# A change to a kernel

A Trainium2 kernel in Tile for eight cores. Each change is traced through the code before it is run; then its result is given, and at the end why.

## The inputs

From the reference program:

~~~python
D_MODEL = 1024
BATCH = 1
SEQ = 512
DEPTH = 2
CHUNK = 64
N_MIXERS = 4
Q_BLOCK = 128
EPS = 1e-6
SUBLN_EPS = 1e-5
NEG = -1e30
N_BUCKETS = 32
MAX_DISTANCE = 128
N_ATT_HEADS = 8
DA_HEADS = N_ATT_HEADS
DA_DIM = D_MODEL // (2 * DA_HEADS)
DA_VDIM = 2 * DA_DIM
CONV_WIDTH = 31
SA_HEADS = N_ATT_HEADS
SA_DIM = D_MODEL // SA_HEADS
SA_LATENT = 256
IDX_HEADS = 8
IDX_DIM = 64
TOPK_MAX = 256
SA_QBLOCK = 64
SA_IN = D_MODEL + SA_LATENT + IDX_HEADS * IDX_DIM + IDX_DIM + IDX_HEADS
SG_CHUNK = 128
SG_WIDTH = 2 * D_MODEL
SG_GROUPS = 8
FFN_DIM = 2816
FFN_CONV = 3
kernel_name = "hybrid_streaming_interleaved_trunk"
~~~

The reference program's inputs, by name, type and shape, before any split over the cores:

~~~text
x: bfloat16 [1, 512, 1024]
c: bfloat16 [1, 1024]
rel_table: bfloat16 [32, 8]
ada_w: bfloat16 [2, 1024, 6144]
ada_b: bfloat16 [2, 6144]
norm_g: bfloat16 [2, 2, 1024]
final_g: bfloat16 [1024]
da_w_in: bfloat16 [1, 1024, 3072]
da_lam: bfloat16 [1, 4, 64]
da_subln_g: bfloat16 [1, 128]
da_w_out: bfloat16 [1, 1024, 1024]
cv_w_pw1: bfloat16 [1, 1024, 2048]
cv_b_pw1: bfloat16 [1, 2048]
cv_w_dw: bfloat16 [1, 31, 1024]
cv_b_dw: bfloat16 [1, 1024]
cv_ln_g: bfloat16 [1, 1024]
cv_ln_b: bfloat16 [1, 1024]
cv_w_pw2: bfloat16 [1, 1024, 1024]
cv_b_pw2: bfloat16 [1, 1024]
sa_w_in: bfloat16 [0, 1024, 1864]
sa_kv_g: bfloat16 [0, 256]
sa_w_uk: bfloat16 [0, 256, 8, 128]
sa_w_uv: bfloat16 [0, 256, 8, 128]
sa_w_out: bfloat16 [0, 1024, 1024]
sg_w_in: bfloat16 [0, 1024, 4096]
sg_b_in: bfloat16 [0, 4096]
sg_ln_g: bfloat16 [0, 2048]
sg_ln_b: bfloat16 [0, 2048]
sg_w_s: bfloat16 [0, 8, 128, 128]
sg_b_s: bfloat16 [0, 8, 128]
sg_w_out: bfloat16 [0, 2048, 1024]
sg_b_out: bfloat16 [0, 1024]
ff_w_up: bfloat16 [2, 1024, 5632]
ff_w_dw: bfloat16 [2, 3, 5632]
ff_b_dw: bfloat16 [2, 5632]
ff_w_down: bfloat16 [2, 2816, 1024]
~~~

## The kernel

This version passes the check below.

~~~python
import numpy as np
import concourse.bass as bass
from concourse import mybir
BF = mybir.dt.bfloat16
F32 = mybir.dt.float32
I32 = mybir.dt.int32
F16 = mybir.dt.float16
ACTF = mybir.ActivationFunctionType
OP = mybir.AluOpType
AX = mybir.AxisListType
GROUPS = [list(range(8))]
NEG = -1e30
LAM0 = 0.2
MW = (128, 128, 96)
def input_shard_spec():
    e = ("core_a", "core_b", "hbm")
    return {
        "rel_table": (None, e),
        "ff_w_down": (None, e, None),
        "cv_w_dw": (None, None, e),
        "cv_b_dw": (None, e),
    }
def _onehot():
    rel = np.arange(-511, 129)
    n = np.abs(rel)
    large = np.full_like(n, 8)
    for i, t in enumerate((12, 16, 23, 32, 46, 64, 91)):
        large = np.where(n >= t, 9 + i, large)
    b = np.where(n < 8, n, large) + np.where(rel > 0, 16, 0)
    oh = np.zeros((32, 640), np.float32)
    oh[b, np.arange(640)] = 1.0
    return oh
RS = -5.0 / 16.0
def kernel(tc, ins, outs):
    import ml_dtypes
    nc = tc.nc
    out = outs[0]
    pid = nc.sync.partition_id()
    oh_dram = nc.inline_tensor(_onehot().astype(ml_dtypes.bfloat16), name="bucket_onehot")
    fv_dram = nc.dram_tensor("fv_scratch", [1, 640], BF)
    eng = {mybir.EngineType.PE, mybir.EngineType.Activation, mybir.EngineType.DVE, mybir.EngineType.SP, mybir.EngineType.Pool}
    with tc.sbuf_pool(name="wp", bufs=1) as wp, tc.sbuf_pool(name="work", bufs=2) as sp, \
            tc.psum_pool(name="ps", bufs=5) as pp, tc.psum_pool(name="po", bufs=1) as pop, \
            tc.psum_pool(name="pb", bufs=2) as pbp, tc.manual_schedule(engines=eng):
        def load(dst, src):
            nc.sync.dma_start(out=dst, in_=src)
        def psum():
            return pp.tile([128, 512], F32, name="ps")
        def psumb(dt=BF):
            return pbp.tile([128, 1024], dt, name="pb")
        def bc(ap, n):
            return ap.unsqueeze(2).to_broadcast([ap.shape[0], ap.shape[1], n])
        def bck(ap):
            return ap.unsqueeze(1).to_broadcast([128, 8, ap.shape[1]])
        V_AB, V_NG, NV1 = 0, 12, 44
        vrow = wp.tile([NV1, 128], BF, name="vrow")
        crow = wp.tile([8, 128], BF, name="crow")
        load(crow[:], ins["c"][0].rearrange("(k p) -> k p", p=128))
        xt = wp.tile([128, 4, 1024], BF, name="xt")
        def load_x(i):
            load(xt[:, i], ins["x"][0, 128 * i:128 * i + 128])
        load_x(0)
        load_x(1)
        ada = [wp.tile([128, 8, 3, 256], BF, name=f"ada{l}") for l in range(2)]
        def load_ada(l, jj, k0):
            load(ada[l][:, k0:k0 + 4, jj, :],
                 ins["ada_w"][l, 128 * k0:128 * k0 + 512, bass.ds(pid * 256 + 2048 * jj, 256)]
                 .rearrange("(k p) c -> p k c", p=128))
        for k0 in (0, 4):
            load_ada(0, 0, k0)
        for a in range(2):
            load(vrow[V_AB + 6 * a:V_AB + 6 * a + 6],
                 ins["ada_b"][:, :].rearrange("l (j q) -> (l j) q", j=3)[:, bass.ds(pid * 256 + 128 * a, 128)])
        tabc = wp.tile([32, 1], BF, name="tabc")
        oh = wp.tile([32, 640], BF, name="oh")
        win = wp.tile([128, 3, 8, 128], BF, name="win")
        def load_win(j, k0):
            load(win[:, j, k0:k0 + 4, :],
                 ins["da_w_in"][0, 128 * k0:128 * k0 + 512, bass.ds(pid * 128 + 1024 * j, 128)]
                 .rearrange("(k p) c -> p k c", p=128))
        load_win(0, 0)
        load(vrow[V_NG:V_NG + 32], ins["norm_g"][:, :, :].rearrange("l n (k p) -> (l n k) p", p=128))
        load(tabc[:], ins["rel_table"][:, :])
        load(oh[:], oh_dram[:, :])
        load_win(0, 4)
        load_win(1, 0)
        V_FG, V_LG, V_LB, V_PB2, V_BD, V_B1, NV2 = 0, 8, 16, 24, 32, 33, 35
        vrow2 = wp.tile([NV2, 128], BF, name="vrow2")
        sgrow = wp.tile([1, 128], BF, name="sgrow")
        lamr = wp.tile([128, 4, 64], BF, name="lamr")
        xo_row = wp.tile([64, 1024], BF, name="xo_row")
        drow = wp.tile([8, 2, 352], BF, name="drow")
        cwr = wp.tile([31, 128], BF, name="cwr")
        bm = wp.tile([128, 512], BF, name="bm")
        wout = wp.tile([128, 8, 1024], BF, name="wout")
        def load_bm():
            load(bm[:], bass.AP(fv_dram, 0, [[1, 128], [1, 512]]))
        def load_rest0():
            small = [(vrow2[V_BD:V_BD + 1], ins["cv_b_dw"][:, :]), (cwr[:], ins["cv_w_dw"][0])]
            for off, nm in ((V_FG, "final_g"), (V_LG, "cv_ln_g"), (V_LB, "cv_ln_b"), (V_PB2, "cv_b_pw2")):
                src = ins[nm][:] if nm == "final_g" else ins[nm][0]
                small.append((vrow2[off:off + 8], src.rearrange("(k p) -> k p", p=128)))
            for i in range(2):
                small.append((vrow2[V_B1 + i:V_B1 + i + 1], ins["cv_b_pw1"][:, bass.ds(pid * 128 + 1024 * i, 128)]))
            for l in range(2):
                for g in range(2):
                    small.append((drow[3 * l:3 * l + 3, g], ins["ff_w_dw"][l, :, bass.ds(pid * 352 + 2816 * g, 352)]))
                    small.append((drow[6 + l:7 + l, g], ins["ff_b_dw"][l:l + 1, bass.ds(pid * 352 + 2816 * g, 352)]))
            for jj in (1, 2):
                for k0 in (0, 4):
                    load_ada(0, jj, k0)
            for h in range(2):
                load(xo_row[32 * h:32 * h + 32], ins["x"][0, bass.ds(pid * 32 + 256 * h, 32), :])
            for r in range(8):
                load(wout[:, r], ins["da_w_out"][0, 128 * r:128 * r + 128])
            return small
        wup, wdn = [], []
        def load_ff(l):
            up = wp.tile([128, 8, 2, 352], BF, name=f"wup{l}", tag=("wup0", "wout")[l])
            dn = wp.tile([128, 3, 1024], BF, name=f"wdn{l}", tag=("wdn0", "win")[l])
            wup.append(up)
            wdn.append(dn)
            nc.vector.memset(up[0:1, 0, 0, 0:2], 0.0)
            for k in range(0, 8, 2):
                for g in range(2):
                    load(up[:, k:k + 2, g], ins["ff_w_up"][l, 128 * k:128 * k + 256, bass.ds(pid * 352 + 2816 * g, 352)]
                         .rearrange("(k p) c -> p k c", p=128))
            for m in range(3):
                load(dn[:MW[m], m], ins["ff_w_down"][l, 128 * m:128 * m + MW[m]])
        pw1 = wp.tile([128, 8, 2, 128], BF, name="pw1")
        pw2 = wp.tile([128, 8, 1024], BF, name="pw2")
        def load_rest1():
            nc.vector.memset(ada[1][0:1, 0, 0, 0:2], 0.0)
            for jj in range(3):
                for k0 in (0, 4):
                    load_ada(1, jj, k0)
            for g in range(2):
                load(pw1[:, :, g], ins["cv_w_pw1"][0, :, bass.ds(pid * 128 + 1024 * g, 128)].rearrange("(k p) c -> p k c", p=128))
        def load_pw2():
            nc.vector.memset(pw2[0:1, 0, 0:2], 0.0)
            for r in range(8):
                load(pw2[:, r], ins["cv_w_pw2"][0, 128 * r:128 * r + 128])
        warm = wp.tile([128, 256], BF, name="warm")
        nc.vector.memset(warm[:], 0.0)
        ident = wp.tile([128, 128], BF, name="ident")
        nc.gpsimd.memset(ident[:], 0.0)
        nc.gpsimd.affine_select(out=ident[:], in_=ident[:], compare_op=OP.not_equal, fill=1.0, base=0,
                                pattern=[[-1, 128]], channel_multiplier=1)
        identh = wp.tile([128, 128], F16, name="identh")
        nc.vector.tensor_copy(identh[:], ident[:])
        anti = wp.tile([128, 128], BF, name="anti")
        nc.gpsimd.memset(anti[:], 0.0)
        nc.gpsimd.affine_select(out=anti[:], in_=anti[:], compare_op=OP.not_equal, fill=1.0, base=-127,
                                pattern=[[1, 128]], channel_multiplier=1)
        ones = wp.tile([128, 128], BF, name="ones")
        nc.vector.memset(ones[:], 1.0 / 1024.0)
        e_hi = float(np.float32(1024e-6).astype(ml_dtypes.bfloat16))
        e_lo = float(np.float32(1024e-6 - e_hi).astype(ml_dtypes.bfloat16))
        epsr = wp.tile([128, 32], BF, name="epsr")
        nc.vector.memset(epsr[:], 0.0)
        nc.vector.memset(epsr[0:1, :], e_hi)
        nc.vector.memset(epsr[32:33, :], e_lo)
        def warm_pe(n):
            ps = psum()
            for _ in range(n):
                nc.tensor.matmul(ps[:, 0:256], warm[:, 0:128], warm[:], start=True, stop=True)
        warm_pe(7)
        pv = psumb()
        nc.tensor.transpose(pv[:, 0:8], crow[:], ident[:8, :8])
        cT = wp.tile([128, 8], F32, name="cT")
        nc.vector.tensor_copy(cT[:], pv[:, 0:8])
        cth = wp.tile([128, 8], F32, name="cth")
        nc.scalar.activation(cth[:], cT[:], ACTF.Tanh, scale=0.5)
        nc.vector.scalar_tensor_tensor(out=cth[:], in0=cth[:], scalar=1.0, in1=cT[:], op0=OP.add, op1=OP.mult)
        cact = wp.tile([128, 8], F16, name="cact")
        nc.vector.tensor_scalar(out=cact[:], in0=cth[:], scalar1=0.5, scalar2=None, op0=OP.mult)
        warm_pe(10)
        vT = wp.tile([128, NV1], F32, name="vT")
        def early_cols():
            pv = psumb()
            nc.tensor.transpose(pv[:, 0:NV1], vrow[:], ident[:NV1, :NV1])
            nc.vector.tensor_copy(vT[:, 0:V_NG], pv[:, 0:V_NG])
            nc.vector.tensor_scalar(out=vT[:, V_NG:NV1], in0=pv[:, V_NG:NV1], scalar1=RS, scalar2=None, op0=OP.mult)
        mods = {}
        def allgather(mine, every, pat, stream):
            with tc.collective(replica_groups=GROUPS, shared_outs=[every], sems=1, stream=stream) as cc:
                (r,) = cc.sems
                inc = cc.remote_dma_broadcast_einops(every, mine, remote_sem=r, repeat=pat)
                cc.wait_inc(r, inc, acquire=[every])
        def alltoall(mine, every, pat, stream):
            with tc.collective(replica_groups=GROUPS, shared_outs=[every], sems=1, stream=stream) as cc:
                (r,) = cc.sems
                inc = cc.remote_dma_broadcast_einops(every, mine, remote_sem=r, rearrange=pat)
                cc.wait_inc(r, inc, acquire=[every])
        def ada_part(l, jjs, tag):
            n = len(jjs)
            ps = psum()
            for i, jj in enumerate(jjs):
                for a in range(2):
                    c0 = 2 * i + a
                    for k in range(8):
                        nc.tensor.matmul(ps[:, c0:c0 + 1], ada[l][:, k, jj, 128 * a:128 * a + 128], cact[:, k:k + 1],
                                         start=(k == 0), stop=(k == 7))
            return lambda: ada_send(l, jjs, tag, ps)
        def ada_send(l, jjs, tag, ps):
            n = len(jjs)
            mine = wp.tile([128, n, 2], F32, name=f"am{tag}")
            bias = vT[:, V_AB:V_AB + 12].rearrange("p (a x) -> p x a", a=2)[:, 3 * l + jjs[0]:3 * l + jjs[0] + n]
            nc.vector.tensor_tensor(out=mine[:], in0=ps[:, 0:2 * n].rearrange("p (j c) -> p j c", c=2), in1=bias, op=OP.add)
            ev = wp.tile([128, n, 16], F32, name=f"ae{tag}")
            allgather(mine[:], ev[:].rearrange("p j (r c) -> p j r c", c=2), "R p j c -> S p j R c", "ada")
            for i, jj in enumerate(jjs):
                mods[(l, 2 * jj)] = ev[:, i, 0:8]
                mods[(l, 2 * jj + 1)] = ev[:, i, 8:16]
        def gain(l, which):
            sc = mods[(l, 1 if which == 0 else 4)]
            a = wp.tile([128, 8], F32, name=f"gain{l}{which}")
            o = V_NG + (l * 2 + which) * 8
            nc.vector.scalar_tensor_tensor(out=a[:], in0=sc, scalar=1.0, in1=vT[:, o:o + 8], op0=OP.add, op1=OP.mult)
            return a[:]
        def rsq(ms, n, fill=None):
            def go():
                if fill:
                    fill.pop(0)()
            y0 = sp.tile([128, n], F32, name=f"rs_y{n}")
            nc.vector.tensor_scalar(out=y0[:].bitcast(I32), in0=ms.bitcast(I32), scalar1=-0.5, scalar2=1597463007.0,
                                    op0=OP.mult, op1=OP.add)
            t = sp.tile([128, n], F32, name=f"rs_t{n}")
            nc.vector.tensor_tensor(out=t[:], in0=y0[:], in1=y0[:], op=OP.mult)
            go()
            nc.vector.tensor_tensor(out=t[:], in0=t[:], in1=ms, op=OP.mult)
            go()
            v = sp.tile([128, n], F32, name=f"rs_v{n}")
            nc.vector.scalar_tensor_tensor(out=v[:], in0=t[:], scalar=-4.2, in1=t[:], op0=OP.add, op1=OP.mult)
            go()
            nc.vector.scalar_tensor_tensor(out=v[:], in0=v[:], scalar=7.0, in1=t[:], op0=OP.add, op1=OP.mult)
            go()
            nc.vector.scalar_tensor_tensor(out=v[:], in0=v[:], scalar=-7.0, in1=y0[:], op0=OP.add, op1=OP.mult)
            go()
            return v
        xo = [wp.tile([128, 8, 32], F32, name=f"xo{h}") for h in range(2)]
        def new_ht(nm):
            t = [wp.tile([128, 8, 258], F16, name=f"ht{nm}{h}", tag=f"ht{h}", bufs=2) for h in range(2)]
            nc.gpsimd.memset(t[0][:, :, 0:2], 0.0)
            return t
        xsq = {}
        def x_sq_a(h):
            ssq = wp.tile([128, 2], F32, name=f"xssq{h}")
            xsq[h] = ssq
            scr = sp.tile([128, 1024], BF, name="xscr", bufs=2)
            nc.scalar.activation(scr[:], xt[:, 2 * h], ACTF.Square, accum_out=ssq[:, 0:1])
            scr2 = sp.tile([128, 1024], BF, name="xscr", bufs=2)
            nc.vector.scalar_tensor_tensor(out=scr2[:], in0=xt[:, 2 * h + 1], scalar=1.0, in1=xt[:, 2 * h + 1],
                                           op0=OP.mult, op1=OP.mult, accum_out=ssq[:, 1:2])
        def x_sq_b(h, fill=None):
            ms = wp.tile([128, 2], F32, name=f"xms{h}")
            nc.vector.tensor_scalar(out=ms[:], in0=xsq[h][:], scalar1=1.0 / 1024, scalar2=1e-6, op0=OP.mult, op1=OP.add)
            r = rsq(ms[:], 2, fill)
            dgr = wp.tile([128, 2, 128], F16, name=f"dgr{h}")
            for i in range(2):
                nc.vector.tensor_scalar(out=dgr[:, i], in0=identh[:], scalar1=r[:, i:i + 1], scalar2=None, op0=OP.mult)
            return dgr
        def x_sq(h):
            x_sq_a(h)
            return x_sq_b(h)
        def x_tr(h, dgr):
            pss = []
            for kk in range(4):
                ps = psum()
                for k in range(2):
                    for i in range(2):
                        nc.tensor.matmul(ps[:, 256 * k + 128 * i:256 * k + 128 * i + 128],
                                         xt[:, 2 * h + i, 128 * (2 * kk + k):128 * (2 * kk + k) + 128], dgr[:, i],
                                         start=True, stop=True)
                pss.append(ps)
            return pss
        def x_ev(h, pss, ht, a1, s1):
            for K in (0, 1, 2, 3, 4, 5, 6, 7):
                src = pss[K // 2][:, 256 * (K % 2):256 * (K % 2) + 256]
                dst = ht[h][:, K, 2:258]
                if K // 2 % 2 == 0:
                    nc.vector.tensor_scalar(out=dst, in0=src, scalar1=a1[:, K:K + 1], scalar2=s1[:, K:K + 1], op0=OP.mult, op1=OP.add)
                else:
                    nc.scalar.activation(dst, src, ACTF.Identity, bias=s1[:, K:K + 1], scale=a1[:, K:K + 1])
        qT = wp.tile([128, 512], F16, name="qT")
        kT = wp.tile([128, 512], F16, name="kT")
        vv = wp.tile([128, 4, 128], BF, name="vv")
        def qkv(h, ht, parts="qkv"):
            ht, o = ht[h], 2
            if "q" in parts:
                pq = psum()
                for k in range(8):
                    nc.tensor.matmul(pq[:, 0:256], win[:, 0, k], ht[:, k, o:o + 256], start=(k == 0), stop=(k == 7))
                nc.vector.tensor_scalar(out=qT[:, 256 * h:256 * h + 256], in0=pq[:, 0:256], scalar1=0.125, scalar2=None, op0=OP.mult)
            if "k" in parts:
                pk = psum()
                for k in range(8):
                    nc.tensor.matmul(pk[:, 0:256], win[:, 1, k], ht[:, k, o:o + 256], start=(k == 0), stop=(k == 7))
                nc.scalar.copy(kT[:, 256 * h:256 * h + 256], pk[:, 0:256])
            if "v" in parts:
                pvv = psum()
                for i in range(2):
                    for k in range(8):
                        nc.tensor.matmul(pvv[:, 128 * i:128 * i + 128], ht[:, k, o + 128 * i:o + 128 * i + 128], win[:, 2, k],
                                         start=(k == 0), stop=(k == 7))
                nc.scalar.copy(vv[:, 2 * h:2 * h + 2].rearrange("p a b -> p (a b)"), pvv[:, 0:256])
        oT = [wp.tile([128, 256], BF, name=f"oT{h}") for h in range(2)]
        oR = [wp.tile([128, 8, 32], BF, name=f"oR{h}") for h in range(2)]
        att = {}
        opsum = {}
        def lg(i):
            w = 128 * (i + 1)
            ps = [psum()[:, 0:w], psum()[:, 0:w]]
            for m in range(2):
                nc.tensor.matmul(ps[m], anti[:], bm[:, 384 - 128 * i:512], start=True, stop=False)
                nc.tensor.matmul(ps[m], qT[64 * m:64 * m + 64, 128 * i:128 * i + 128], kT[64 * m:64 * m + 64, 0:w],
                                 start=False, stop=True)
            sm = sp.tile([128, 2], F32, name="sm")
            nm = sp.tile([128, 2], F32, name="nm")
            es = []
            for m in range(2):
                nc.vector.tensor_reduce(out=nm[:, m:m + 1], in_=ps[m], axis=AX.X, op=OP.max, negate=True)
                e = sp.tile([128, 512], F16, name=f"e{m}")
                nc.scalar.activation(e[:, 0:w], ps[m], ACTF.Exp, bias=nm[:, m:m + 1], accum_out=sm[:, m:m + 1])
                es.append(e)
            att[i] = (es, sm)
        def sm2(i):
            w = 128 * (i + 1)
            es, sm = att[i]
            rs = sp.tile([128, 2], F32, name="rs")
            nc.vector.reciprocal(rs[:], sm[:])
            nc.vector.tensor_tensor(out=rs[:, 1:2], in0=rs[:, 1:2], in1=nlam[:], op=OP.mult)
            p1 = sp.tile([128, 512], F16, name="p1")
            nc.vector.tensor_scalar(out=p1[:, 0:w], in0=es[0][:, 0:w], scalar1=rs[:, 0:1], scalar2=None, op0=OP.mult)
            p = sp.tile([128, 512], F16, name="p")
            nc.vector.scalar_tensor_tensor(out=p[:, 0:w], in0=es[1][:, 0:w], scalar=rs[:, 1:2], in1=p1[:, 0:w],
                                           op0=OP.mult, op1=OP.add)
            att[i] = p
        def tp(i):
            h, ii = i // 2, i % 2
            w = 128 * (i + 1)
            p = att[i]
            if ii == 0:
                opsum[h] = (pop.tile([128, 512], F32, name="po"), sp.tile([128, 2], F32, name="ossq"))
            ops, ossq = opsum[h]
            pb = psumb(F16)
            for kb in range(i + 1):
                nc.tensor.transpose(pb[:, 128 * kb:128 * kb + 128], p[:, 128 * kb:128 * kb + 128], identh[:])
            pT = sp.tile([128, 512], F16, name="pT")
            nc.scalar.copy(pT[:, 0:w], pb[:, 0:w])
            for kb in range(i + 1):
                nc.tensor.matmul(ops[:, 128 * ii:128 * ii + 128], pT[:, 128 * kb:128 * kb + 128], vv[:, kb],
                                 start=(kb == 0), stop=(kb == i))
            scr = sp.tile([128, 128], BF, name="oscr")
            nc.scalar.activation(scr[:], ops[:, 128 * ii:128 * ii + 128], ACTF.Square, accum_out=ossq[:, ii:ii + 1])
        def subln(h, fill=None):
            ops, ossq = opsum[h]
            ms = sp.tile([128, 2], F32, name="oms")
            nc.vector.tensor_scalar(out=ms[:], in0=ossq[:], scalar1=1.0 / 128, scalar2=1e-5, op0=OP.mult, op1=OP.add)
            r = rsq(ms[:], 2, fill)
            on = sp.tile([128, 2, 128], F16, name="on")
            for ii in range(2):
                nc.vector.tensor_scalar(out=on[:, ii], in0=ops[:, 128 * ii:128 * ii + 128], scalar1=r[:, ii:ii + 1],
                                        scalar2=None, op0=OP.mult)
            att["on"] = on
        def o_send(h):
            on = att["on"]
            pb = psumb(F16)
            for ii in range(2):
                nc.tensor.transpose(pb[:, 128 * ii:128 * ii + 128], on[:, ii], identh[:])
            nc.vector.tensor_scalar(out=oT[h][:], in0=pb[:, 0:256], scalar1=sg8[:, 0:1], scalar2=None, op0=OP.mult)
            alltoall(oT[h][:].rearrange("p (s j) -> p s j", s=8), oR[h][:], "R p S j -> S p R j", f"s{h}")
        def proj_tok(w, rhs, g, h):
            ps = psum()
            for m in range(8):
                for r in range(8):
                    nc.tensor.matmul(ps[:, 32 * m:32 * m + 32], w[:, r, 128 * m:128 * m + 128], rhs[:, r],
                                     start=(r == 0), stop=(r == 7))
            t = sp.tile([128, 8, 32], F32, name="rt")
            nc.vector.tensor_tensor(out=t[:], in0=ps[:, 0:256].rearrange("p (m j) -> p m j", m=8), in1=bc(g, 32), op=OP.mult)
            nc.vector.tensor_tensor(out=xo[h][:], in0=xo[h][:], in1=t[:], op=OP.add)
        nst = {}
        def norm_a(h, a):
            xa = sp.tile([128, 8, 32], F32, name="xa")
            nc.gpsimd.tensor_tensor(out=xa[:], in0=xo[h][:], in1=bc(a, 32), op=OP.mult)
            sq = sp.tile([128, 8, 32], BF, name="sq")
            nc.scalar.activation(sq[:], xo[h][:], ACTF.Square)
            nst[h] = (xa, sq)
        def norm_b(h, s, name, dt=F16, fill=None):
            xa, sq = nst[h]
            ps = psum()
            nc.tensor.matmul(ps[:, 0:32], ones[:], epsr[:], start=True, stop=False)
            for k in range(8):
                nc.tensor.matmul(ps[:, 0:32], ones[:], sq[:, k], start=False, stop=(k == 7))
            r = rsq(ps[:, 0:32], 32, fill)
            dst = sp.tile([128, 8, 32], dt, name="hm")
            if s is None:
                nc.vector.tensor_tensor(out=dst[:], in0=xa[:], in1=bck(r[:]), op=OP.mult)
            else:
                nc.vector.tensor_tensor(out=xa[:], in0=xa[:], in1=bck(r[:]), op=OP.mult)
                nc.vector.tensor_tensor(out=dst[:], in0=xa[:], in1=bc(s, 32), op=OP.add)
            return dst
        def gather(h, s, ht, name, fill=None):
            hm = norm_b(h, s, name, fill=fill)
            if h == 1 and name != "B":
                nc.gpsimd.tensor_copy(ht[1][:, :, 0:2], ht[0][:, :, 256:258])
            allgather(hm[:], ht[h][:, :, 2:258].rearrange("p k (r j) -> p k r j", r=8),
                      "R p k j -> S p k R j", f"s{h}")
        dT = wp.tile([128, 6, 8], F32, name="dT")
        cvs = {}
        def up(h, l, ht, q, defer=False):
            m, g = q // 2, q % 2
            mw = MW[m]
            if q == 0:
                cvs[("hid", h)] = wp.tile([128, 3, 256], BF, name=f"hid{h}")
            ps = psum()
            for k in range(8):
                nc.tensor.matmul(ps[:mw, 0:258], wup[l][:, k, g, 128 * m:128 * m + mw], ht[h][:, k, :],
                                 start=(k == 0), stop=(k == 7))
            t = sp.tile([128, 256], F32, name=f"cvt{g}")
            nc.scalar.activation(t[:mw], ps[:mw, 2:258], ACTF.Identity, bias=dT[:mw, q, 6 + l:7 + l],
                                 scale=dT[:mw, q, 3 * l + 2:3 * l + 3])
            def f1():
                nc.vector.scalar_tensor_tensor(out=t[:mw], in0=ps[:mw, 1:257], scalar=dT[:mw, q, 3 * l + 1:3 * l + 2],
                                               in1=t[:mw], op0=OP.mult, op1=OP.add)
            def f2():
                o = sp.tile([128, 256], BF, name=f"cvo{g}")
                nc.vector.scalar_tensor_tensor(out=o[:mw], in0=ps[:mw, 0:256], scalar=dT[:mw, q, 3 * l:3 * l + 1],
                                               in1=t[:mw], op0=OP.mult, op1=OP.add)
                cvs[(h, q)] = o
            if defer:
                return [f1, f2]
            f1()
            f2()
        def silu(h, m):
            mw = MW[m]
            sg = sp.tile([128, 256], BF, name="sg")
            nc.scalar.activation(sg[:mw], cvs[(h, 2 * m)][:mw], ACTF.Silu)
            cvs[("sg", h)] = sg
        def hmul(h, m):
            mw = MW[m]
            nc.vector.tensor_tensor(out=cvs[("hid", h)][:mw, m], in0=cvs[("sg", h)][:mw], in1=cvs[(h, 2 * m + 1)][:mw], op=OP.mult)
        def down(h, l, g, part):
            hid = cvs[("hid", h)]
            if part == 0:
                cvs[("dn", h)] = [psum() for _ in range(4)]
                for m in range(8):
                    for kt in range(2):
                        nc.tensor.matmul(cvs[("dn", h)][m // 2][:, 256 * (m % 2):256 * (m % 2) + 256],
                                         wdn[l][:MW[kt], kt, 128 * m:128 * m + 128], hid[:MW[kt], kt],
                                         start=(kt == 0 and m % 2 == 0), stop=False)
                return
            pd = wp.tile([128, 8, 256], BF, name=f"pd{h}")
            for m in range(8):
                ps = cvs[("dn", h)][m // 2][:, 256 * (m % 2):256 * (m % 2) + 256]
                if m % 2 == 0:
                    for b in range(2):
                        nc.tensor.matmul(cvs[("dn", h)][m // 2][:, 256 * b:256 * b + 256], wdn[l][:MW[2], 2, 128 * (m + b):128 * (m + b) + 128],
                                         hid[:MW[2], 2], start=False, stop=(b == 1))
                dst = pd[:, m, :]
                src = ps
                if m // 2 % 2 == 0:
                    nc.vector.tensor_scalar(out=dst, in0=src, scalar1=g[:, m:m + 1], scalar2=None, op0=OP.mult)
                else:
                    nc.scalar.activation(dst, src, ACTF.Copy, scale=g[:, m:m + 1])
            rv = wp.tile([128, 8, 256], BF, name=f"rv{l}{h}", tag=f"rv{h}")
            alltoall(pd[:].rearrange("p m (s j) -> p m s j", s=8), rv[:].rearrange("p r (m j) -> p r m j", m=8), "R p m S j -> S p R m j", f"s{h}")
            cvs[("rv", h)] = rv
        def sum_rv(h, a):
            rv = cvs[("rv", h)]
            ps = psum()
            for r in range(8):
                nc.tensor.matmul(ps[:, 0:256], ident[:], rv[:, r], start=(r == 0), stop=(r == 7))
            nc.vector.tensor_tensor(out=xo[h][:], in0=ps[:, 0:256].rearrange("p (m j) -> p m j", m=8), in1=xo[h][:], op=OP.add)
            norm_a(h, a)
        def ups(h, l, ht, ms, flush=True):
            for m in ms:
                up(h, l, ht, 2 * m)
                if ("pend", h) in cvs:
                    hmul(h, cvs.pop(("pend", h)))
                up(h, l, ht, 2 * m + 1)
                silu(h, m)
                cvs[("pend", h)] = m
            if flush:
                hmul(h, cvs.pop(("pend", h)))
        gb = wp.tile([128, 542], BF, name="gb")
        cR = [wp.tile([128, 8, 32], BF, name=f"cR{h}") for h in range(2)]
        def conf_up(h, ht):
            ht, o = ht[h], 2
            pa, pg = psum(), psum()
            for k in range(8):
                nc.tensor.matmul(pg[:, 0:256], pw1[:, k, 1], ht[:, k, o:o + 256], start=(k == 0), stop=(k == 7))
            for k in range(8):
                nc.tensor.matmul(pa[:, 0:256], pw1[:, k, 0], ht[:, k, o:o + 256], start=(k == 0), stop=(k == 7))
            t = sp.tile([128, 256], F32, name="glt", tag="cvt0")
            nc.scalar.activation(t[:], pg[:, 0:256], ACTF.Tanh, bias=bgh[:, 0:1], scale=0.5)
            av = sp.tile([128, 256], F32, name="gla", tag="cvt1")
            nc.vector.tensor_scalar(out=av[:], in0=pa[:, 0:256], scalar1=vT2[:, V_B1:V_B1 + 1], scalar2=None, op0=OP.add)
            nc.vector.scalar_tensor_tensor(out=gb[:, 30 + 256 * h:286 + 256 * h], in0=t[:], scalar=1.0, in1=av[:], op0=OP.add, op1=OP.mult)
        def conv(h, t0, t1):
            if t0 == 0:
                cvs[("pc", h)] = pop.tile([128, 512], F32, name="po")
            pc = cvs[("pc", h)]
            for tap in range(t0, t1):
                nc.tensor.matmul(pc[:, 0:256], dg[:, tap], gb[:, 256 * h + tap:256 * h + tap + 256], start=(tap == 0), stop=(tap == 30))
            if t1 < 31:
                return
            cb = wp.tile([128, 256], BF, name=f"cb{h}")
            nc.vector.tensor_scalar(out=cb[:], in0=pc[:, 0:256], scalar1=vT2[:, V_BD:V_BD + 1], scalar2=None, op0=OP.add)
            alltoall(cb[:].rearrange("p (s j) -> p s j", s=8), cR[h][:], "R p S j -> S p R j", f"s{h}")
        def add_pbg(h):
            nc.vector.tensor_tensor(out=xo[h][:], in0=xo[h][:], in1=bc(pbg[:], 32), op=OP.add)
        def ln(h, fill=None):
            sq = sp.tile([128, 8, 32], BF, name="sq")
            nc.scalar.activation(sq[:], cR[h][:], ACTF.Square)
            ps = psum()
            for k in range(8):
                nc.tensor.matmul(ps[:, 0:32], ones[:], cR[h][:, k], start=(k == 0), stop=(k == 7))
            for k in range(8):
                nc.tensor.matmul(ps[:, 32:64], ones[:], sq[:, k], start=(k == 0), stop=(k == 7))
            m2 = sp.tile([128, 32], F32, name="mu")
            nc.scalar.activation(m2[:], ps[:, 0:32], ACTF.Square)
            xc = sp.tile([128, 8, 32], F32, name="xc")
            nc.vector.tensor_tensor(out=xc[:], in0=cR[h][:], in1=bck(ps[:, 0:32]), op=OP.subtract)
            xg = sp.tile([128, 8, 32], F32, name="xa")
            nc.gpsimd.tensor_tensor(out=xg[:], in0=xc[:], in1=bc(vT2[:, V_LG:V_LG + 8], 32), op=OP.mult)
            va = sp.tile([128, 32], F32, name="va")
            nc.vector.scalar_tensor_tensor(out=va[:], in0=ps[:, 32:64], scalar=1e-6, in1=m2[:], op0=OP.add, op1=OP.subtract)
            nc.vector.tensor_scalar(out=va[:], in0=va[:], scalar1=1e-6, scalar2=None, op0=OP.max)
            r = rsq(va[:], 32, fill)
            nc.vector.tensor_tensor(out=xg[:], in0=xg[:], in1=bck(r[:]), op=OP.mult)
            nc.vector.tensor_tensor(out=xg[:], in0=xg[:], in1=bc(vT2[:, V_LB:V_LB + 8], 32), op=OP.add)
            si = sp.tile([128, 8, 32], BF, name="si")
            nc.scalar.activation(si[:], xg[:], ACTF.Silu)
            cvs[("si", h)] = si
        def finish(h, fill=None):
            hf = norm_b(h, None, "f", BF, fill=fill)
            pb = psumb()
            for k in range(8):
                nc.tensor.transpose(pb[:32, 128 * k:128 * k + 128], hf[:, k], ident[:])
            fo = wp.tile([32, 1024], BF, name=f"fo{h}")
            nc.vector.tensor_copy(fo[:, 0:512], pb[:32, 0:512])
            nc.scalar.copy(fo[:, 512:1024], pb[:32, 512:1024])
            fr = wp.tile([32, 8, 1024], BF, name=f"fr{h}", tag=("pw2", "ada0")[h])
            allgather(fo[:], fr[:], "R p f -> S p R f", f"s{h}")
            nc.sync.dma_start(out=out[0, 256 * h:256 * h + 256, :].rearrange("(r j) c -> j r c", r=8), in_=fr[:])
        ht0 = new_ht("0")
        dgr0 = x_sq(0)
        early_cols()
        fps, fps2 = psum(), psum()
        nc.tensor.matmul(fps[0:1, 0:320], tabc[:], oh[:, 0:320], start=True, stop=True)
        nc.tensor.matmul(fps2[0:1, 0:320], tabc[:], oh[:, 320:640], start=True, stop=True)
        fvr = wp.tile([1, 640], BF, name="fvr")
        nc.scalar.copy(fvr[:, 0:320], fps[0:1, 0:320])
        nc.scalar.copy(fvr[:, 320:640], fps2[0:1, 0:320])
        nc.scalar.dma_start(out=fv_dram[:, :], in_=fvr[:])
        ada_part(0, [0], "00")()
        nc.vector.memset(win[0:1, 1, 4, 0:2], 0.0)
        load_win(1, 4)
        load_win(2, 0)
        load_win(2, 4)
        load_bm()
        load(lamr[:], ins["da_lam"][0].partition_broadcast(128))
        load(sgrow[:], ins["da_subln_g"][:, :])
        load_x(2)
        load_x(3)
        small = load_rest0()
        pss = x_tr(0, dgr0)
        a1 = gain(0, 0)
        s1 = mods[(0, 0)]
        x_ev(0, pss, ht0, a1, s1)
        qkv(0, ht0)
        lp = wp.tile([128, 2, 64], F32, name="lp")
        nc.vector.tensor_tensor(out=lp[:], in0=lamr[:, 0:4:2, :], in1=lamr[:, 1:4:2, :], op=OP.mult)
        ls = wp.tile([128, 2], F32, name="ls")
        nc.vector.tensor_reduce(out=ls[:], in_=lp[:], axis=AX.X, op=OP.add)
        le = wp.tile([128, 2], F32, name="le")
        nc.scalar.activation(le[:], ls[:], ACTF.Exp)
        nlam = wp.tile([128, 1], F32, name="nlam")
        nc.vector.scalar_tensor_tensor(out=nlam[:], in0=le[:, 1:2], scalar=-LAM0, in1=le[:, 0:1], op0=OP.add, op1=OP.subtract)
        psg = psumb()
        nc.tensor.transpose(psg[:, 0:1], sgrow[:], ident[:1, :1])
        sg8 = wp.tile([128, 1], F32, name="sg8")
        nc.vector.tensor_scalar(out=sg8[:], in0=psg[:, 0:1], scalar1=(1.0 - LAM0) * RS, scalar2=None, op0=OP.mult)
        nc.vector.memset(bm[64:128, 448:512], NEG)
        lg(0)
        lg(1)
        warm_pe(6)
        sm2(0)
        tp(0)
        warm_pe(3)
        sm2(1)
        tp(1)
        x_sq_a(1)
        send = ada_part(0, [1, 2], "01")
        warm_pe(8)
        subln(0, [send])
        o_send(0)
        load_ff(0)
        for a in small:
            load(*a)
        dgr1 = x_sq_b(1)
        pb = psumb()
        for k in range(8):
            nc.tensor.transpose(pb[:, 64 * k:64 * k + 64], xo_row[:, 128 * k:128 * k + 128], ident[:64, :64])
        for h in range(2):
            nc.scalar.copy(xo[h][:], pb[:, 0:512].rearrange("p (k a j) -> p a k j", k=8, a=2)[:, h])
        warm_pe(6)
        pss = x_tr(1, dgr1)
        x_ev(1, pss, ht0, a1, s1)
        g1 = mods[(0, 2)]
        a2 = gain(0, 1)
        proj_tok(wout, oR[0], g1, 0)
        norm_a(0, a2)
        qkv(1, ht0, "qk")
        htA = new_ht("A")
        gather(0, mods[(0, 3)], htA, "A")
        lg(2)
        qkv(1, ht0, "v")
        lg(3)
        sm2(2)
        warm_pe(4)
        tp(2)
        sm2(3)
        pv2 = psumb()
        nc.tensor.transpose(pv2[:, 0:NV2], vrow2[:], ident[:NV2, :NV2])
        vT2 = wp.tile([128, NV2], F32, name="vT2")
        nc.vector.tensor_scalar(out=vT2[:, 0:16], in0=pv2[:, 0:16], scalar1=RS, scalar2=None, op0=OP.mult)
        nc.vector.tensor_copy(vT2[:, 16:NV2], pv2[:, 16:NV2])
        bgh = wp.tile([128, 1], F32, name="bgh")
        nc.vector.tensor_scalar(out=bgh[:], in0=vT2[:, V_B1 + 1:V_B1 + 2], scalar1=0.5, scalar2=None, op0=OP.mult)
        pb = psumb()
        for m in range(3):
            for g in range(2):
                nc.tensor.transpose(pb[:MW[m], 8 * (2 * m + g):8 * (2 * m + g) + 8], drow[:, g, 128 * m:128 * m + MW[m]], ident[:8, :8])
        nc.vector.tensor_copy(dT[:, 0:4], pb[:, 0:32].rearrange("p (a b) -> p a b", b=8))
        nc.vector.tensor_copy(dT[:96, 4:6], pb[:96, 32:48].rearrange("p (a b) -> p a b", b=8))
        up(0, 0, htA, 0)
        tp(3)
        tsil = sp.tile([128, 2], F32, name="tsil")
        nc.scalar.activation(tsil[:], warm[:, 0:2], ACTF.Silu)
        f = up(0, 0, htA, 1, defer=True)
        subln(1, f)
        silu(0, 0)
        up(0, 0, htA, 2)
        hmul(0, 0)
        o_send(1)
        load_rest1()
        up(0, 0, htA, 3)
        silu(0, 1)
        f = up(0, 0, htA, 4, defer=True)
        proj_tok(wout, oR[1], g1, 1)
        norm_a(1, a2)
        f[0]()
        f[1]()
        hmul(0, 1)
        f = up(0, 0, htA, 5, defer=True)
        gather(1, mods[(0, 3)], htA, "A", fill=f)
        silu(0, 2)
        hmul(0, 2)
        pc = psumb()
        nc.tensor.transpose(pc[:, 0:31], cwr[:], ident[:31, :31])
        cw = wp.tile([128, 31], BF, name="cw")
        nc.vector.tensor_scalar(out=cw[:], in0=pc[:, 0:31], scalar1=0.5, scalar2=None, op0=OP.mult)
        nc.vector.memset(gb[:, 0:30], 0.0)
        dg = wp.tile([128, 31, 128], BF, name="dg", tag="xt")
        for t0 in range(0, 31, 4):
            t1 = min(31, t0 + 4)
            nc.gpsimd.tensor_tensor(out=dg[:, t0:t1], in0=ident[:].unsqueeze(1).to_broadcast([128, t1 - t0, 128]),
                                    in1=bc(cw[:, t0:t1], 128), op=OP.mult)
        g2a = mods[(0, 5)]
        down(0, 0, g2a, 0)
        down(0, 0, g2a, 1)
        ada_part(1, [0, 1, 2], "1")()
        load_pw2()
        ups(1, 0, htA, [0, 1], flush=False)
        b1 = gain(1, 0)
        b2 = gain(1, 1)
        g1b = mods[(1, 2)]
        pbg = wp.tile([128, 8], F32, name="pbg")
        nc.vector.tensor_tensor(out=pbg[:], in0=g1b, in1=vT2[:, V_PB2:V_PB2 + 8], op=OP.mult)
        htB = new_ht("B")
        def ffn_tail(l, ht, a, g, after):
            up(1, l, ht, 4)
            hmul(1, cvs.pop(("pend", 1)))
            sum_rv(0, a)
            f = up(1, l, ht, 5, defer=True)
            after([f[0], f[1], lambda: silu(1, 2), lambda: None, lambda: hmul(1, 2)])
            down(1, l, g, 0)
            down(1, l, g, 1)
        ffn_tail(0, htA, b1, g2a, lambda f: gather(0, mods[(1, 0)], htB, "B", fill=f))
        conf_up(0, htB)
        sum_rv(1, b1)
        conv(0, 0, 8)
        gather(1, mods[(1, 0)], htB, "B")
        conv(0, 8, 31)
        load_ff(1)
        conf_up(1, htB)
        add_pbg(0)
        ln(0)
        add_pbg(1)
        conv(1, 0, 16)
        proj_tok(pw2, cvs[("si", 0)], g1b, 0)
        norm_a(0, b2)
        conv(1, 16, 31)
        htC = new_ht("C")
        gather(0, mods[(1, 3)], htC, "C")
        ln(1)
        ups(0, 1, htC, [0], flush=False)
        proj_tok(pw2, cvs[("si", 1)], g1b, 1)
        norm_a(1, b2)
        f = up(0, 1, htC, 2, defer=True)
        gather(1, mods[(1, 3)], htC, "C", fill=[lambda: hmul(0, cvs.pop(("pend", 0)))] + f)
        up(0, 1, htC, 3)
        silu(0, 1)
        cvs[("pend", 0)] = 1
        ups(0, 1, htC, [2])
        fg = vT2[:, V_FG:V_FG + 8]
        g2b = mods[(1, 5)]
        down(0, 1, g2b, 0)
        down(0, 1, g2b, 1)
        ups(1, 1, htC, [0, 1], flush=False)
        ffn_tail(1, htC, fg, g2b, lambda f: finish(0, fill=f))
        sum_rv(1, fg)
        finish(1)
~~~

## The check

Each version is built for the chip and then run in the instruction-level simulator with its race detector on. The run must end, and the outputs must be finite and agree with the reference within bounds. A version can fail by a data race, a semaphore race, a deadlock, NaN or inf, wrong values, a read of memory that it has not written, or a refusal by the build. The simulator fills memory that was never written with NaN and refuses most reads of bytes that still belong to an earlier tile. Tile gives a tile its slot at its first write; tiles of one tag take their slots in the order in which the code first writes them, while other ready work may be reordered; a deadlock over slots is found when the kernel is built.

## Change 1, to the kernel above

~~~diff
--- before.py
+++ after.py
@@ -53,7 +53,8 @@
         def bck(ap):
             return ap.unsqueeze(1).to_broadcast([128, 8, ap.shape[1]])
         V_AB, V_NG, NV1 = 0, 12, 44
-        vrow = wp.tile([NV1, 128], BF, name="vrow")
+        abrow = wp.tile([12, 128], BF, name="abrow")
+        ngrow = wp.tile([32, 128], BF, name="ngrow")
         crow = wp.tile([8, 128], BF, name="crow")
         load(crow[:], ins["c"][0].rearrange("(k p) -> k p", p=128))
         xt = wp.tile([128, 4, 1024], BF, name="xt")
@@ -69,7 +70,7 @@
         for k0 in (0, 4):
             load_ada(0, 0, k0)
         for a in range(2):
-            load(vrow[V_AB + 6 * a:V_AB + 6 * a + 6],
+            load(abrow[6 * a:6 * a + 6],
                  ins["ada_b"][:, :].rearrange("l (j q) -> (l j) q", j=3)[:, bass.ds(pid * 256 + 128 * a, 128)])
         tabc = wp.tile([32, 1], BF, name="tabc")
         oh = wp.tile([32, 640], BF, name="oh")
@@ -79,7 +80,7 @@
                  ins["da_w_in"][0, 128 * k0:128 * k0 + 512, bass.ds(pid * 128 + 1024 * j, 128)]
                  .rearrange("(k p) c -> p k c", p=128))
         load_win(0, 0)
-        load(vrow[V_NG:V_NG + 32], ins["norm_g"][:, :, :].rearrange("l n (k p) -> (l n k) p", p=128))
+        load(ngrow[:], ins["norm_g"][:, :, :].rearrange("l n (k p) -> (l n k) p", p=128))
         load(tabc[:], ins["rel_table"][:, :])
         load(oh[:], oh_dram[:, :])
         load_win(0, 4)
@@ -106,13 +107,20 @@
                 for g in range(2):
                     small.append((drow[3 * l:3 * l + 3, g], ins["ff_w_dw"][l, :, bass.ds(pid * 352 + 2816 * g, 352)]))
                     small.append((drow[6 + l:7 + l, g], ins["ff_b_dw"][l:l + 1, bass.ds(pid * 352 + 2816 * g, 352)]))
+            small = small[-8:] + small[:-8]
+            def one():
+                if small:
+                    load(*small.pop(0))
             for jj in (1, 2):
                 for k0 in (0, 4):
                     load_ada(0, jj, k0)
-            for h in range(2):
-                load(xo_row[32 * h:32 * h + 32], ins["x"][0, bass.ds(pid * 32 + 256 * h, 32), :])
+                    one()
             for r in range(8):
                 load(wout[:, r], ins["da_w_out"][0, 128 * r:128 * r + 128])
+                one()
+                if r in (1, 3):
+                    h = r // 2
+                    load(xo_row[32 * h:32 * h + 32], ins["x"][0, bass.ds(pid * 32 + 256 * h, 32), :])
             return small
         wup, wdn = [], []
         def load_ff(l):
@@ -134,6 +142,8 @@
             for jj in range(3):
                 for k0 in (0, 4):
                     load_ada(1, jj, k0)
+        def load_pw1():
+            nc.vector.memset(pw1[0:1, 0, 0, 0:2], 0.0)
             for g in range(2):
                 load(pw1[:, :, g], ins["cv_w_pw1"][0, :, bass.ds(pid * 128 + 1024 * g, 128)].rearrange("(k p) c -> p k c", p=128))
         def load_pw2():
@@ -176,11 +186,14 @@
         nc.vector.tensor_scalar(out=cact[:], in0=cth[:], scalar1=0.5, scalar2=None, op0=OP.mult)
         warm_pe(10)
         vT = wp.tile([128, NV1], F32, name="vT")
-        def early_cols():
+        def ab_cols():
             pv = psumb()
-            nc.tensor.transpose(pv[:, 0:NV1], vrow[:], ident[:NV1, :NV1])
-            nc.vector.tensor_copy(vT[:, 0:V_NG], pv[:, 0:V_NG])
-            nc.vector.tensor_scalar(out=vT[:, V_NG:NV1], in0=pv[:, V_NG:NV1], scalar1=RS, scalar2=None, op0=OP.mult)
+            nc.tensor.transpose(pv[:, 0:12], abrow[:], ident[:12, :12])
+            nc.vector.tensor_copy(vT[:, 0:12], pv[:, 0:12])
+        def ng_cols():
+            pv = psumb()
+            nc.tensor.transpose(pv[:, 0:32], ngrow[:], ident[:32, :32])
+            nc.vector.tensor_scalar(out=vT[:, V_NG:NV1], in0=pv[:, 0:32], scalar1=RS, scalar2=None, op0=OP.mult)
         mods = {}
         def allgather(mine, every, pat, stream):
             with tc.collective(replica_groups=GROUPS, shared_outs=[every], sems=1, stream=stream) as cc:
@@ -545,31 +558,37 @@
             allgather(fo[:], fr[:], "R p f -> S p R f", f"s{h}")
             nc.sync.dma_start(out=out[0, 256 * h:256 * h + 256, :].rearrange("(r j) c -> j r c", r=8), in_=fr[:])
         ht0 = new_ht("0")
-        dgr0 = x_sq(0)
-        early_cols()
-        fps, fps2 = psum(), psum()
+        x_sq_a(0)
+        send = ada_part(0, [0], "00")
+        dgr0 = x_sq_b(0, [ab_cols, send])
+        warm_pe(4)
+        pss = x_tr(0, dgr0)
+        nc.vector.memset(win[0:1, 1, 4, 0:2], 0.0)
+        load_win(1, 4)
+        ng_cols()
+        fps, fps2 = psum(), pop.tile([128, 512], F32, name="po")
         nc.tensor.matmul(fps[0:1, 0:320], tabc[:], oh[:, 0:320], start=True, stop=True)
         nc.tensor.matmul(fps2[0:1, 0:320], tabc[:], oh[:, 320:640], start=True, stop=True)
         fvr = wp.tile([1, 640], BF, name="fvr")
         nc.scalar.copy(fvr[:, 0:320], fps[0:1, 0:320])
         nc.scalar.copy(fvr[:, 320:640], fps2[0:1, 0:320])
         nc.scalar.dma_start(out=fv_dram[:, :], in_=fvr[:])
-        ada_part(0, [0], "00")()
-        nc.vector.memset(win[0:1, 1, 4, 0:2], 0.0)
-        load_win(1, 4)
         load_win(2, 0)
+        load_bm()
         load_win(2, 4)
-        load_bm()
         load(lamr[:], ins["da_lam"][0].partition_broadcast(128))
         load(sgrow[:], ins["da_subln_g"][:, :])
         load_x(2)
         load_x(3)
-        small = load_rest0()
-        pss = x_tr(0, dgr0)
+        load_rest0()
         a1 = gain(0, 0)
         s1 = mods[(0, 0)]
         x_ev(0, pss, ht0, a1, s1)
-        qkv(0, ht0)
+        qkv(0, ht0, "qk")
+        nc.vector.memset(bm[64:128, 448:512], NEG)
+        lg(0)
+        qkv(0, ht0, "v")
+        lg(1)
         lp = wp.tile([128, 2, 64], F32, name="lp")
         nc.vector.tensor_tensor(out=lp[:], in0=lamr[:, 0:4:2, :], in1=lamr[:, 1:4:2, :], op=OP.mult)
         ls = wp.tile([128, 2], F32, name="ls")
@@ -582,9 +601,6 @@
         nc.tensor.transpose(psg[:, 0:1], sgrow[:], ident[:1, :1])
         sg8 = wp.tile([128, 1], F32, name="sg8")
         nc.vector.tensor_scalar(out=sg8[:], in0=psg[:, 0:1], scalar1=(1.0 - LAM0) * RS, scalar2=None, op0=OP.mult)
-        nc.vector.memset(bm[64:128, 448:512], NEG)
-        lg(0)
-        lg(1)
         warm_pe(6)
         sm2(0)
         tp(0)
@@ -597,8 +613,6 @@
         subln(0, [send])
         o_send(0)
         load_ff(0)
-        for a in small:
-            load(*a)
         dgr1 = x_sq_b(1)
         pb = psumb()
         for k in range(8):
@@ -615,13 +629,10 @@
         qkv(1, ht0, "qk")
         htA = new_ht("A")
         gather(0, mods[(0, 3)], htA, "A")
+        load_rest1()
         lg(2)
         qkv(1, ht0, "v")
         lg(3)
-        sm2(2)
-        warm_pe(4)
-        tp(2)
-        sm2(3)
         pv2 = psumb()
         nc.tensor.transpose(pv2[:, 0:NV2], vrow2[:], ident[:NV2, :NV2])
         vT2 = wp.tile([128, NV2], F32, name="vT2")
@@ -635,17 +646,24 @@
                 nc.tensor.transpose(pb[:MW[m], 8 * (2 * m + g):8 * (2 * m + g) + 8], drow[:, g, 128 * m:128 * m + MW[m]], ident[:8, :8])
         nc.vector.tensor_copy(dT[:, 0:4], pb[:, 0:32].rearrange("p (a b) -> p a b", b=8))
         nc.vector.tensor_copy(dT[:96, 4:6], pb[:96, 32:48].rearrange("p (a b) -> p a b", b=8))
-        up(0, 0, htA, 0)
+        sm2(2)
+        f0 = up(0, 0, htA, 0, defer=True)
+        tp(2)
+        sm2(3)
+        f1 = up(0, 0, htA, 1, defer=True)
         tp(3)
+        for fn in f0:
+            fn()
         tsil = sp.tile([128, 2], F32, name="tsil")
         nc.scalar.activation(tsil[:], warm[:, 0:2], ACTF.Silu)
-        f = up(0, 0, htA, 1, defer=True)
-        subln(1, f)
+        subln(1, f1)
         silu(0, 0)
         up(0, 0, htA, 2)
         hmul(0, 0)
         o_send(1)
-        load_rest1()
+        load_pw1()
+        asend = ada_part(1, [0, 1, 2], "1")
+        asend()
         up(0, 0, htA, 3)
         silu(0, 1)
         f = up(0, 0, htA, 4, defer=True)
@@ -664,16 +682,16 @@
         nc.vector.tensor_scalar(out=cw[:], in0=pc[:, 0:31], scalar1=0.5, scalar2=None, op0=OP.mult)
         nc.vector.memset(gb[:, 0:30], 0.0)
         dg = wp.tile([128, 31, 128], BF, name="dg", tag="xt")
+        g2a = mods[(0, 5)]
+        down(0, 0, g2a, 0)
+        down(0, 0, g2a, 1)
+        ups(1, 0, htA, [0], flush=False)
+        load_pw2()
         for t0 in range(0, 31, 4):
             t1 = min(31, t0 + 4)
             nc.gpsimd.tensor_tensor(out=dg[:, t0:t1], in0=ident[:].unsqueeze(1).to_broadcast([128, t1 - t0, 128]),
                                     in1=bc(cw[:, t0:t1], 128), op=OP.mult)
-        g2a = mods[(0, 5)]
-        down(0, 0, g2a, 0)
-        down(0, 0, g2a, 1)
-        ada_part(1, [0, 1, 2], "1")()
-        load_pw2()
-        ups(1, 0, htA, [0, 1], flush=False)
+        ups(1, 0, htA, [1], flush=False)
         b1 = gain(1, 0)
         b2 = gain(1, 1)
         g1b = mods[(1, 2)]
~~~

### Trace

1. The diff, hunk by hunk.
   - `vrow` becomes `abrow` [12,128] and `ngrow` [32,128]; their loads follow.
   - `load_rest0`: `small` is rotated by eight, `one()` issues one entry per call, and the `xo_row` loads move into the `wout` loop.
   - `load_rest1` loses its `pw1` loads to a new `load_pw1`, which has its own memset.
   - `early_cols` splits into `ab_cols` and `ng_cols`, each with a `pb` bank.
   - Opening: `ab_cols` and the `send` returned by `ada_part(0, [0], "00")` go into the fill of `x_sq_b(0)`. `x_tr(0)` comes before the `fps` matmuls, `fps2` moves to tag `po`, and `load_bm` moves up one place.
   - `load_rest0()` drops its result; `lg(0)` and `lg(1)` move up around the `v` part of `qkv`.
   - The loop `for a in small: load(*a)` is removed.
   - `load_rest1()` moves after the first A gather. `sm2(2)`, `tp(2)`, `sm2(3)` and two deferred `up` calls are re-interleaved.
   - `load_pw1` is called after `o_send(1)`, where `load_rest1()` stood, and `ada_part(1, ...)` moves there; the `dg` build and `load_pw2` move after the first `ups(1, ...)` piece.

2. Split rows. Does every column of `vT` get a writer before its reader? `abrow` gets rows 0–5 and 6–11 from two loads, and `ngrow` all 32. `ab_cols` transposes 12 rows with `ident[:12, :12]` into `vT[:, 0:12]`; `ng_cols` writes `vT[:, 12:44]`. The bias in `ada_send` lies in 0:12, and the fill list is `[ab_cols, send]`, so the copy is traced first. `gain(0, 0)` reads from column 12, after `ng_cols`. All 44 columns are covered.

3. Fill mechanics. `rsq` calls `go()` five times, and each call pops one entry while the list is non-empty. Two entries therefore run at the first two calls, and three calls do nothing.

4. PSUM slots at the opening. Tag `ps` has five slots. The two early `warm_pe` tiles take slots 0 and 1, the ada tile takes 2, `warm_pe(4)` takes 3, and the four tiles of `x_tr` take 4, 0, 1, and 2 or 3. Slot 2 frees when the DVE add in `ada_send` has read it; that add waits for matmuls and `ab_cols`, and stands behind the earlier DVE work of `x_sq_a(0)` and `x_sq_b(0)`. `fps` takes the other of slots 2 and 3; slot 3 is free once the warm matmuls finish. `fps2` takes the single `po` slot, freed by `nc.scalar.copy(fvr[:, 320:640], ...)`, long before `tp(0)` wants it. The transposed tiles wait for `x_ev`, which needs the gather, and the gather needs none of these slots. No cycle appears.

5. Gating memset on `win[0:1, 1, 4, 0:2]`. It holds `load_win(1, 4)` on the sync queue behind DVE work. That work needs `crow`, `xt` blocks 0 and 1, `abrow` and `ada[0]` part 0, and all of those loads are issued earlier on sync. The queue cannot wait on itself here.

6. `load_bm` reads `fv_dram`. It is still traced after `nc.scalar.dma_start(out=fv_dram[:, :], in_=fvr[:])`. The Trainium skill's DMA page says a DMA that reads what another wrote needs the first one's completion semaphore; Tile generates its semaphores from tracked accesses, and the read stays behind the write in the trace. The relation is unaltered.

7. `load_rest0`, counted by hand. `small` starts with two entries, `vrow2[V_BD]` and `cwr`. The four-name loop adds `V_FG`, `V_LG`, `V_LB`, `V_PB2`, making six. Two `V_B1` rows make eight. The l, g loop adds 2 × 2 × 2 = 8 `drow` entries. Total: 16.
   After `small = small[-8:] + small[:-8]` the order is eight `drow` entries, then BD, `cwr`, FG, LG, LB, PB2, B1+0, B1+1.
   Is every entry issued? `one()` sits inside the `k0` loop: jj in (1, 2) times k0 in (0, 4) gives 4 calls. The `r` loop gives 8. That is 12 calls, each popping one entry.
   Trips: calls 1–4 load `drow` entries 1–4. At r = 0 the fifth entry goes, at r = 3 the eighth. r = 4 loads BD, r = 5 `cwr`, r = 6 FG, r = 7 LG. Four entries remain: LB, PB2 and both B1 rows.

8. Who issues the remaining four? `load_rest0` still ends with `return small`, but the call site is now a bare `load_rest0()`, and `for a in small: load(*a)` is gone. No other line calls `one` or writes `vrow2`. Rows written are 0–7 (FG), 8–15 (LG) and 32 (BD). Rows 16–23 (LB), 24–31 (PB2) and 33–34 (B1) have no writer. `vrow2` has its own tag in a `bufs=1` pool, so nothing else fills those bytes under that name.

9. The first reader is `nc.tensor.transpose(pv2[:, 0:NV2], vrow2[:], ident[:NV2, :NV2])` with NV2 = 35. It reads all 35 partitions, 18 of them never written. This instruction is unconditional on every core, and no schedule supplies the bytes. The simulator holds NaN there. The transposed result feeds `vT2`, read by `bgh`, `pbg`, `conf_up` and `ln`.

10. The other moved pieces, briefly. `drow` is complete (8 of 8) before `dT` is built, and `dT` is built before the first `up`. `cwr` is loaded. Both `xo_row` halves load at r = 1 and r = 3.

11. `up(0, 0, htA, 0, defer=True)` and the q = 1 call hold two `ps` slots across `tp(2)` and `tp(3)`, which use `pb` and `po` only. `f0` runs before `silu(0, 0)`, and `f1` runs inside `subln(1, f1)` before `hmul(0, 0)`. Their `cvt0` and `cvt1` tiles are one each of two buffers.

12. `ada_part(1, ...)` reads `ada[1]`, whose loads come earlier, after the A gather; its results reach `mods` before `gain(1, 0)`. `load_pw1` precedes `conf_up`. `dg` takes the slot of `xt`, whose last reader `x_tr(1)` is earlier, and is written before `conv(0, 0, 8)`. `ups(1, ..., [0])` leaves `pend` for the `[1]` call to pop. Nothing here competes with step 9.

13. Weighing. The one fault found is the lost tail of `small`: 16 entries, 12 pops, no drain. It is certain on every schedule and is met at the `vrow2` transpose. The forecast is a read of memory never written, with NaN as its visible consequence should the check report only values.

Verdict before the run: it reads memory that it has not written, or goes out of bounds (chance of passing: 3 in 100).

### Result

The version produced NaN or inf.

~~~text
concourse.bass_interp.WorkerFailure: Worker process crashed during simulation: 1 (exit code 1), 2 (exit code 1), 3 (exit code 1), 4 (exit code 1), 5 (exit code 1), 6 (exit code 1), 7 (exit code 1), 8 (exit code 1)
Worker 1 raised bass_rust.NonfiniteError: pb_787 has 2304 nan elements, 94.73684210526315%
(The other workers' errors are in this exception's `raised`, and on stderr.)
~~~

## Trying a fix

Steps 7 and 8 found it: four entries of `small` stay unissued. The message's 2304 is 128 × 18, and 94.74 % makes the operand 128 × 19: `pv2[:, 16:NV2]`, tag `pb`, where only column 32 (`V_BD`) has data. Draining at the end of `load_rest0` supplies them.

~~~diff
--- before.py
+++ after.py
@@ -122,5 +122,6 @@
                     h = r // 2
                     load(xo_row[32 * h:32 * h + 32], ins["x"][0, bass.ds(pid * 32 + 256 * h, 32), :])
-            return small
+            while small:
+                one()
         wup, wdn = [], []
         def load_ff(l):
~~~

All 16 entries are now issued: 12 in the two loops and 4 in the drain, before the `vrow2` transpose in the code. They write rows that nothing else writes, wait for no slot and add no SBUF. The build already accepted the slots, and the simulation got as far as `pv2`. The remaining risk is a fault after that point, in the changed `load_pw1`, `ada_part(1, ...)` or `dg` lines; their writers and readers stay in order. Chance of passing: 93 in 100.

The patched version passed the check.

The run confirms that the drain supplies the missing rows and that no second fault stops this check; the patched version was not run on a chip. It cures the fault. The last four loads are not spread among the `wout` loads but follow them in one group. They could also be issued after `load_ff(0)`, from the returned list. The changed `load_pw1`, `ada_part(1, ...)` and `dg` lines passed only together, so none is proven alone.

## Why change 1 failed

The deciding rule comes from the code and the check: every row whose values are used, here by the copy after the transpose, must have been written first, and only the loads in `small` write the rows of `vrow2`. Before the change, `small = load_rest0()` kept the list and `for a in small: load(*a)` issued all of it before the transpose of `vrow2`.

On a chip (not run) the code shows harm: the layer-norm bias and the two convolution biases would be leftover SBUF bytes, so the outputs would not follow the inputs.

The trace in hindsight. Steps 7 and 8 decided it, and the drain that passed bears them out. Step 13 is false in "is met at the `vrow2` transpose", taken as the place of the report: the reported figures fit the 19-column copy after the transpose, not the 35-column transpose itself (128 × 35 = 4480 elements). Its added clause, NaN as the visible consequence, is what the run showed. The failing run shows that the unwritten read was let through and the NaN caught at a later read, of a `pb` tile. It does not settle the gating and `dg` steps beyond that point, though the patched version passed with those lines unchanged. Step 11 is loose on the slots: the q = 1 call is traced after `tp(2)`, so only the q = 0 slot is held across both `tp` calls; nothing turned on it. No second fault was named, and the patched version met none.

To carry over. When a bulk drain of a list of loads is replaced by one load per loop trip, count the entries against the trips and check who issues the remainder and which rows of the target tile stay unwritten.
